# A change to a kernel

A Trainium2 kernel in raw Bass. Each change is traced through the code before it is run; then its result is given, and at the end why.

## The inputs

From the reference program:

~~~python
D_MODEL = 1024
BATCH = 1
SEQ = 256
DEPTH = 2
CONV_WIDTH = 512
CONV_HEADS = 8
CONV_HEAD_DIM = CONV_WIDTH // CONV_HEADS
CONV_K = 3
GMLP_WIDTH = 512
GMLP_HEADS = 4
GMLP_HEAD_DIM = GMLP_WIDTH // GMLP_HEADS
CHUNK = 128
MIX_WIDTH = CONV_WIDTH + GMLP_WIDTH
IN_PROJ_WIDTH = 3 * CONV_WIDTH + 2 * GMLP_WIDTH
D_FF_DENSE = 2816
N_EXPERTS = 8
TOP_K = 2
D_FF_EXPERT = 3584
N_DENSE = (DEPTH + 1) // 2
N_MOE = DEPTH // 2
ALPHA = (2 * DEPTH) ** 0.25
BETA = (8 * DEPTH) ** -0.25
LN_EPS = 1e-5
RMS_EPS = 1e-6
kernel_name = "hybrid_conv_sgu_moe_deepnorm"
_drawn_inputs = setup_inputs
def setup_inputs(seed: int = 0) -> dict:
    key = jax.random.key(seed)
    ks = jax.random.split(key, 24)
    n = jax.random.normal
    f32 = jnp.float32
    return {
        "x": n(ks[0], (BATCH, SEQ, D_MODEL), f32),
        "w_in": n(ks[1], (DEPTH, D_MODEL, IN_PROJ_WIDTH), f32) * D_MODEL ** -0.5,
        "conv_w": n(ks[2], (DEPTH, CONV_K, CONV_WIDTH), f32) * CONV_K ** -0.5,
        "v_g": 1.0 + 0.01 * n(ks[3], (DEPTH, GMLP_WIDTH), f32),
        "v_b": 0.01 * n(ks[4], (DEPTH, GMLP_WIDTH), f32),
        "w_s": n(ks[5], (DEPTH, GMLP_HEADS, CHUNK, CHUNK), f32) * CHUNK ** -0.5,
        "b_s": 1.0 + 0.01 * n(ks[6], (DEPTH, GMLP_HEADS, CHUNK), f32),
        "out_g": 1.0 + 0.01 * n(ks[7], (DEPTH, MIX_WIDTH), f32),
        "w_out": n(ks[8], (DEPTH, MIX_WIDTH, D_MODEL), f32) * (BETA * MIX_WIDTH ** -0.5),
        "ln1_g": 1.0 + 0.01 * n(ks[9], (DEPTH, D_MODEL), f32),
        "ln1_b": 0.01 * n(ks[10], (DEPTH, D_MODEL), f32),
        "ln2_g": 1.0 + 0.01 * n(ks[11], (DEPTH, D_MODEL), f32),
        "ln2_b": 0.01 * n(ks[12], (DEPTH, D_MODEL), f32),
        "w_gate": n(ks[13], (N_DENSE, D_MODEL, D_FF_DENSE), f32) * D_MODEL ** -0.5,
        "w_up": n(ks[14], (N_DENSE, D_MODEL, D_FF_DENSE), f32) * D_MODEL ** -0.5,
        "w_down": n(ks[15], (N_DENSE, D_FF_DENSE, D_MODEL), f32) * (BETA * D_FF_DENSE ** -0.5),
        "w_router": n(ks[16], (N_MOE, D_MODEL, N_EXPERTS), f32) * D_MODEL ** -0.5,
        "we_gate": n(ks[17], (N_MOE, N_EXPERTS, D_MODEL, D_FF_EXPERT), f32) * D_MODEL ** -0.5,
        "we_up": n(ks[18], (N_MOE, N_EXPERTS, D_MODEL, D_FF_EXPERT), f32) * D_MODEL ** -0.5,
        "we_down": n(ks[19], (N_MOE, N_EXPERTS, D_FF_EXPERT, D_MODEL), f32) * (BETA * D_FF_EXPERT ** -0.5),
    }
def setup_inputs(seed=0):
    import zlib
    import numpy as np
    out = dict(_drawn_inputs(seed))
    spreads = {}
    factors = {'v_g': 8.0,
     'v_b': 8.0,
     'b_s': 8.0,
     'out_g': 8.0,
     'ln1_g': 3.076,
     'ln1_b': 2.963,
     'ln2_g': 3.458,
     'ln2_b': 3.134}
    for name, (base, spread) in spreads.items():
        noise = np.random.default_rng([zlib.crc32(name.encode()), seed]).standard_normal(out[name].shape)
        drawn = base * np.exp(spread * noise) if base else spread * noise
        out[name] = __import__('jax').numpy.asarray(drawn.astype(out[name].dtype))
    for name, factor in factors.items():
        out[name] = (out[name] * factor).astype(out[name].dtype)
    return out
~~~

## The kernel

This version passes the check below. Parts that the changes do not touch are left out, as marked.

~~~python
import concourse.bass as bass
from concourse import mybir
from contextlib import ExitStack
P = 128
BANK = 512
DEPTH = 2
ALPHA = (2 * DEPTH) ** 0.25
LN_EPS = 1e-5
RMS_EPS = 1e-6
TOP_K = 2
def hybrid_trunk_kernel(nc, x_in, w_in, conv_w, v_g, v_b, w_s, b_s, out_g, w_out, ln1_g, ln1_b, ln2_g, ln2_b,
                        w_gate, w_up, w_down, w_router, we_gate, we_up, we_down, out):
# ... lines 13 to 18 left out
    ds = bass.ds
    _, TOK, D = x_in.shape
    NT = TOK // P
    KD = D // P
# ... lines 23 to 27 left out
    E = we_gate.shape[1]
    FF_D = w_gate.shape[2]
    FF_E = we_gate.shape[3]
# ... lines 31 to 35 left out
    COL = 512
    MIX = 2 * 5 + 4
    GROUPS = FF_D // HALF
    STEPS = FF_E // COL
    E_PIECES = 6 * STEPS
    DENSE_AT = MIX
    MIX1_AT = DENSE_AT + 3 * GROUPS
    MOE_AT = MIX1_AT + MIX
# ... lines 44 to 53 left out
    def step_down(s):
        return step_at(s + 1) + 4 if s < STEPS - 1 else E_PIECES - 2
    ctx = ExitStack()
    with ctx:
        def sb(name, shape, dt=f32):
            return ctx.enter_context(nc.sbuf_tensor(name, shape, dt))
        def sem(name):
            return ctx.enter_context(nc.semaphore(name))
# ... lines 62 to 69 left out
        hT_hi = sb("hT_hi", [P, 4 * TOK], f32r)
        hT_lo = sb("hT_lo", [P, 4 * TOK], f32r)
        pick = sb("pick", [P, NT, TOK], f32r)
        pickT = sb("pickT", [P, NT, TOK], f32r)
# ... lines 74 to 78 left out
        ident = sb("ident", [P, P])
        mean_conv = sb("mean_conv", [P, P])
        mean_gmlp = sb("mean_gmlp", [P, P])
        before = sb("before", [P, P])
# ... lines 83 to 108 left out
        xT_hi, xT_lo, y_hi, y_lo, xg_hi, xg_lo = (
            a[:, :].rearrange("p (k t) -> p k t", k=KD) for a in (t_hi, t_lo, a_hi, a_lo, a_hi, a_lo))
        x_hi, x_lo, ys_hi, ys_lo = (
# ... lines 112 to 123 left out
        combine = small[:, 112:128].rearrange("p (n e) -> p n e", n=NT)
# ... lines 125 to 135 left out
        LN_C = [O_G + DEPTH * KD * (1 + i) for i in range(4)]
# ... lines 137 to 139 left out
        def out_g_col(l, c):
            return chan[:, O_G + l * KD + c:O_G + l * KD + c + 1]
        def ln_col(which, l, k):
            i = LN_C[which] + l * KD + k
            return chan[:, i:i + 1]
        accp = ctx.enter_context(nc.psum_tensor("accp", [P, 4, BANK], f32))
        turn = ctx.enter_context(nc.psum_tensor("turn", [P, 4, BANK], f32))
        acc_half = accp[:, :, :].rearrange("p b (c s) -> p (b c) s", c=2)
        turn_half = turn[:, :, :].rearrange("p b (c s) -> p (b c) s", c=2)
        def tile_sum(n):
            return accp[:, 2 * n:2 * n + 2, :].rearrange("p b c -> p (b c)")
        slot_filled = [sem(f"slot_filled{i}") for i in range(RING)]
        low_affine = [sem(f"low_affine{n}") for n in range(NT)]
        high_affine = [sem(f"high_affine{n}") for n in range(NT)]
        x1_product, x1_affine = sem("x1_product"), sem("x1_affine")
        vrows_reloaded, ln_reloaded = sem("vrows_reloaded"), sem("ln_reloaded")
        hi_done, split_done, piece_used = sem("hi_done"), sem("split_done"), sem("piece_used")
        x_loaded, ws_loaded, chan_loaded, vrows_loaded, bs_loaded, ln_loaded, wr_loaded = (
            sem(n) for n in ("x_loaded", "ws_loaded", "chan_loaded", "vrows_loaded", "bs_loaded", "ln_loaded",
                             "wr_loaded"))
        ident_zero, ident_ready, consts_ready, before_ones, ws_masked, mean_conv_ready = (
            sem(n) for n in ("ident_zero", "ident_ready", "consts_ready", "before_ones", "ws_masked",
                             "mean_conv_ready"))
        x_transposed, ws_transposed, chan_transposed = sem("x_transposed"), sem("ws_transposed"), sem("chan_transposed")
        wsT_ready, chan_ready, xT_hi_ready, xT_ready = (
            sem(n) for n in ("wsT_ready", "chan_ready", "xT_hi_ready", "xT_ready"))
        z_done, v_gelu, v_var, v_rstd, v_ready, cg_ready, q_ready, zb_ready, y_conv_raw = (
            sem(n) for n in ("z_done", "v_gelu", "v_var", "v_rstd", "v_ready", "cg_ready", "q_ready", "zb_ready",
                             "y_conv_raw"))
        u_gelu, y_gmlp_raw, conv_squared, gmlp_squared = (
            sem(n) for n in ("u_gelu", "y_gmlp_raw", "conv_squared", "gmlp_squared"))
        conv_mean, gmlp_mean, rms_log, rms_ready, y_normed, y_hi_ready, y_ready = (
            sem(n) for n in ("conv_mean", "gmlp_mean", "rms_log", "rms_ready", "y_normed", "y_hi_ready", "y_ready"))
        sum_done, ln_var, ln_rstd, ln_coef, ln_norm, x_affine, affine_step = (
            sem(n) for n in ("sum_done", "ln_var", "ln_rstd", "ln_coef", "ln_norm", "x_affine", "affine_step"))
        silu_ready, h_whole, h_hi_ready, h_ready = (sem(n) for n in ("silu_ready", "h_whole", "h_hi_ready", "h_ready"))
# ... lines 176 to 183 stand in the diff
        out_ready, out_written, dve_step = sem("out_ready"), sem("out_written"), sem("dve_step")
        def upto(p, e=0):
# ... lines 186 to 191 stand in the diff
            def load(p, src, e=0):
                if p >= RING:
                    sp.wait_ge(split_done, upto(p - RING, e))
                dst = raw[:, p % RING, :].rearrange("p (k f) -> p k f", k=src.shape[1])
                sp.dma_start(dst, src).then_inc(slot_filled[p % RING], 16)
            def columns(w, c0):
                return w[:, c0:c0 + HALF].rearrange("(k p) f -> p k f", p=P)
            def rows(w, r0):
                return w[r0:r0 + HALF, :].rearrange("(j p) d -> p j d", p=P)
            def mixer(at, l, between):
                for i, c0 in enumerate((CW, 2 * CW, 3 * CW + GW, 0, 3 * CW)):
                    for half in range(2):
                        load(at + 2 * i + half, columns(w_in[l], c0 + half * HALF))
                    between(i)
                for i in range(4):
                    load(at + 10 + i, rows(w_out[l], i * HALF))
            def small_inputs(i):
                if i == 0:
                    sp.dma_start(ws_raw, w_s.rearrange("l h t s -> t (l h) s")).then_inc(ws_loaded, 16)
                if i == 1:
                    for j, a in enumerate((v_g, v_b)):
# ... lines 213 to 215 left out
                if i == 4:
                    for j, a in enumerate((ln1_g, ln1_b)):
# ... lines 218 to 227 left out
            with sp.Fori(0, E) as e:
                wg, wu, wd = (w[0, ds(e, 1)].rearrange("o (k p) f -> p (o k) f", p=P) for w in (we_gate, we_up, we_down))
                for s in range(STEPS + 1):
                    if s < STEPS:
                        for i, w in enumerate((wg, wu)):
                            for half in range(2):
                                load(MOE_AT + step_at(s) + 2 * i + half,
                                     w[:, half * KD // 2:(half + 1) * KD // 2, s * COL:(s + 1) * COL], e)
                    if s:
                        for half in range(2):
                            j0 = 4 * (s - 1) + 2 * half
                            load(MOE_AT + step_down(s - 1) + half, wd[:, j0:j0 + 2, :], e)
# ... lines 240 to 244 left out
        def _(pool):
            nc.gpsimd.memset(ident[:], 0.0).then_inc(ident_zero, 1)
# ... lines 247 to 268 left out
            def layer_norm(number, following):
# ... lines 270 to 272 left out
                for n in range(NT if number < 2 else 1):
                    pool.wait_ge(x_transposed, transposed(number + 1, n))
                    nc.gpsimd.tensor_tensor(x[:, n, :], x[:, n, :], ln_rows[:, 0, :],
                                            ALU.mult).then_inc(affine_step, 1)
                    pool.wait_ge(affine_step, NT * number + n + 1)
                    nc.gpsimd.tensor_tensor(x[:, n, :], x[:, n, :], ln_rows[:, 1, :], ALU.add).then_inc(x_affine, 1)
# ... lines 279 to 294 left out
            for n in range(NT):
                pool.wait_ge(x_lo_ready, n + 1)
                nc.gpsimd.tensor_scalar(x[:, n, :], x[:, n, :], ALPHA, None, ALU.mult).then_inc(acc_added, 1)
# ... lines 298 to 300 left out
        def _(act):
# ... lines 302 to 308 left out
            def split_hi(p, e=0):
                act.wait_ge(slot_filled[p % RING], e * (16 * TURNS) + 16 * (p // RING + 1))
                if p >= PARTS:
                    act.wait_ge(piece_used, upto(p - PARTS, e))
                nc.scalar.copy(w_hi[:, p % PARTS, :], raw[:, p % RING, :]).then_inc(hi_done, 1)
            def splits(first, last, e=0):
                for p in range(first, last + 1):
                    split_hi(p, e)
            def used(p, e=0):
                act.wait_ge(piece_used, upto(p, e))
            def round_xT(build, n, half, source):
                nc.scalar.copy(xT_hi[:, 4 * half:4 * half + 4, n * P:(n + 1) * P], source).then_inc(xT_hi_ready, 1)
# ... lines 321 to 334 left out
            def normalise(number):
                for n in range(NT):
                    act.wait_ge(ln_coef, NT * number + n + 1)
                    for half in range(2):
                        cols = slice(half * D // 2, (half + 1) * D // 2)
# ... lines 340 to 346 left out
            for l in range(DEPTH):
                at = l * MIX1_AT
                for i in range(2):
                    used(at + i)
                    nc.scalar.copy(cg[:, 2 * i:2 * i + 2, :],
                                   turn_half[:, 4 + 2 * i:6 + 2 * i, :]).then_inc(cg_ready, 1)
                    split_hi(at + 3 + i)
                splits(at + 5, at + 7)
                for n in range(NT):
                    used(at + 5)
                    nc.scalar.activation(v[:, n, :], accp[:, n, :], ACT.Gelu).then_inc(v_gelu, 1)
# ... lines 358 to 389 left out
                roots(1, gmlp_mean, turn_half[:, 4:8, :], zb2)
                round_y(1)
                splits(at + 13, at + 14)
                if l == 0:
# ... lines 394 to 396 left out
                    splits(at + 15, at + 16)
                    for j in range(GROUPS):
                        if 0 < j < GROUPS - 1:
                            split_hi(dense_gate(j + 1))
                        used(dense_up(j))
                        nc.scalar.activation(silu_buf[:, j % 2], turn_half[:, 4 * (j % 2):4 * (j % 2) + 2, :],
# ... lines 403 to 408 left out
                        nc.scalar.copy(h_hi[:, j % 2], h_buf[:, j % 2]).then_inc(h_hi_ready, 1)
# ... lines 410 to 413 left out
                    splits(MIX1_AT + 1, MIX1_AT + 2)
                else:
                    normalise(2)
                    transposed_hi(3, 0, 1)
                    splits(MOE_AT + 1, MOE_AT + 2)
            act.wait_ge(gap_ready, 1)
            nc.scalar.activation(exp_gap, gap, ACT.Exp).then_inc(gap_exp, 1)
            for n in range(NT):
                act.wait_ge(x1_affine if n else x_affine, 1 if n else NT * 2 + 1)
                nc.scalar.copy(x_hi[:, n, :], x[:, n, :]).then_inc(x_hi_ready, 1)
            act.wait_ge(counts_ready, 1)
            def expert(e, tiles):
                def split_e(first, last):
                    splits(MOE_AT + first, MOE_AT + last, e)
                def silu_step(s):
                    used(MOE_AT + step_at(s) + 1, e)
                    if tiles == 1:
                        nc.scalar.activation(silu_e[:, s % 2, :], turn[:, 2 * (s % 2), :],
                                             ACT.Silu).then_inc(e_silu, 1)
                    else:
                        nc.scalar.activation(silu_e, turn[:, 0:4:2, :], ACT.Silu).then_inc(e_silu, 1)
                def round_h(s):
                    act.wait_ge(e_hT, e * STEPS + (s + 1))
                    if tiles == 1:
                        nc.scalar.copy(hT_hi[:, (s % 2) * BANK:(s % 2 + 1) * BANK],
                                       accp[:, 2 + s % 2, :]).then_inc(e_hT_hi, 1)
# ... lines 440 to 452 stand in the diff
                for s in range(1, STEPS):
                    b = step_at(s)
                    split_e(b, b + 3)
                    silu_step(s)
                    if tiles == 1:
                        round_h(s - 1)
# ... lines 459 to 478 stand in the diff
            def step(ins):
                steps[0] += 1
                ins.then_inc(dve_step, 1)
                dve.wait_ge(dve_step, steps[0])
            def rest_of(out, whole, hi):
                return nc.vector.tensor_tensor(out, whole, hi.bitcast(f32), ALU.subtract)
            def split_lo(p, e=0):
                dve.wait_ge(hi_done, upto(p, e))
                rest_of(w_lo[:, p % PARTS, :], raw[:, p % RING, :], w_hi[:, p % PARTS, :]).then_inc(split_done, 1)
            def splits(first, last, e=0):
                for p in range(first, last + 1):
                    split_lo(p, e)
            def used(p, e=0):
                dve.wait_ge(piece_used, upto(p, e))
            def rest_of_xT(build, n, half, source):
                dve.wait_ge(xT_hi_ready, transposed(build, n, half))
                at = slice(n * P, (n + 1) * P)
                rest_of(xT_lo[:, 4 * half:4 * half + 4, at], source,
                        xT_hi[:, 4 * half:4 * half + 4, at]).then_inc(xT_ready, 1)
            def transposed_rest(build, which, l):
                for n in range(NT):
                    at = slice(n * P, (n + 1) * P)
                    for half in range(n, 2):
                        dve.wait_ge(x_transposed, transposed(build, n, half))
                        for k in range(4):
                            i = 4 * half + k
                            last = nc.vector.tensor_scalar(xT[:, i, at], turn[:, 2 * n + half, k * P:(k + 1) * P],
                                                           ln_col(which, l, i), ln_col(which + 1, l, i),
                                                           ALU.mult, ALU.add)
# ... lines 508 to 519 left out
            def coefficients(number, n):
                dve.wait_ge(ln_rstd, NT * number + n + 1)
                nc.vector.scalar_tensor_tensor(out=shift[:, n:n + 1], in0=mv[n][:, 0:1], scalar=-1.0,
                                               in1=rstd[:, 2 + n:3 + n], op0=ALU.mult, op1=ALU.mult).then_inc(ln_coef, 1)
            def layer_norm(number, last_piece):
                for n in range(NT):
                    if number:
                        dve.wait_ge(x_affine, NT * (number - 1) + n + 1)
                    for half in range(2):
# ... lines 529 to 532 left out
                        cols = slice(half * BANK, (half + 1) * BANK)
# ... lines 534 to 541 left out
            def choose(e):
# ... lines 543 to 545 left out
                last.then_inc(pick_ready, 1)
# ... lines 547 to 555 left out
            for l in range(DEPTH):
# ... lines 557 to 559 left out
                if l == 0:
                    dve.wait_ge(chan_transposed, 1)
                    nc.vector.tensor_copy(chan[:], accp[:, 1, 0:N_CHAN]).then_inc(chan_ready, 1)
# ... lines 563 to 565 left out
                for i in range(2):
# ... lines 567 to 569 left out
                    nc.vector.tensor_tensor(q[:, 2 * i:2 * i + 2, 2:], turn_half[:, 2 * i:2 * i + 2, :],
                                            cg[:, 2 * i:2 * i + 2, :], ALU.mult).then_inc(q_ready, 1)
# ... lines 572 to 578 left out
                for k in range(1, TAPS):
                    for c in range(CB):
                        last = nc.vector.scalar_tensor_tensor(out=conv[:, c, :], in0=q[:, c, k:k + TOK],
# ... lines 582 to 586 left out
                for n in range(NT):
# ... lines 588 to 593 left out
                    nc.vector.tensor_tensor(v[:, n, :], v[:, n, :], v_rows[:, 1, :], ALU.add).then_inc(v_ready, 1)
                    if n == 0:
                        split_lo(at + 8)
                for i in range(2):
                    used(at + 6 + i)
                    nc.vector.tensor_tensor(y[:, 2 * i:2 * i + 2, :], turn_half[:, 4 + 2 * i:6 + 2 * i, :],
                                            conv[:, 2 * i:2 * i + 2, :], ALU.mult).then_inc(y_conv_raw, 1)
                splits(at + 9, at + 11)
                def over_rms(group, buf):
                    c0 = CB * group
                    for i in range(2):
                        dve.wait_ge(rms_ready, 4 * l + 2 * group + i + 1)
                        for c in (2 * i, 2 * i + 1):
                            last = nc.vector.scalar_tensor_tensor(out=y[:, c0 + c, :], in0=y[:, c0 + c, :],
# ... lines 608 to 610 left out
                def rest_of_y(group):
                    c0 = CB * group
                    dve.wait_ge(y_hi_ready, 2 * l + group + 1)
                    rest_of(y_lo[:, c0:c0 + CB, :], y[:, c0:c0 + CB, :], y_hi[:, c0:c0 + CB, :]).then_inc(y_ready, 1)
# ... lines 615 to 618 left out
                for i in range(2):
                    for n in range(NT):
                        last = nc.vector.tensor_tensor(zb[:, 2 * i:2 * i + 2, n, :],
# ... lines 622 to 626 left out
                for i in range(2):
                    dve.wait_ge(u_gelu, 2 * l + i + 1)
                    nc.vector.tensor_tensor(y[:, CB + 2 * i:CB + 2 * i + 2, :], y[:, CB + 2 * i:CB + 2 * i + 2, :],
                                            zb2[:, 2 * i:2 * i + 2, :], ALU.mult).then_inc(y_gmlp_raw, 1)
# ... lines 631 to 635 left out
                if l == 0:
# ... lines 637 to 639 left out
                    for j in range(GROUPS):
# ... lines 641 to 643 left out
                        nc.vector.tensor_tensor(h_buf[:, j % 2], turn_half[:, 4 * (j % 2) + 2:4 * (j % 2) + 4, :],
                                                silu_buf[:, j % 2], ALU.mult).then_inc(h_whole, 1)
# ... lines 646 to 650 left out
                        rest_of(h_lo[:, j % 2], h_buf[:, j % 2], h_hi[:, j % 2]).then_inc(h_ready, 1)
# ... lines 652 to 656 left out
                else:
# ... lines 658 to 660 left out
                    nc.vector.tensor_tensor(x[:, 1, :], x[:, 1, :], ln_rows[:, 0, :], ALU.mult).then_inc(x1_product, 1)
                    dve.wait_ge(x1_product, 1)
                    nc.vector.tensor_tensor(x[:, 1, :], x[:, 1, :], ln_rows[:, 1, :], ALU.add).then_inc(x1_affine, 1)
# ... lines 664 to 666 left out
            step(nc.vector.tensor_copy(logits, accp[:, 0, 0:NT * E].rearrange("p (n e) -> p n e", n=NT)))
            for values, peak, chosen in ((logits, top, first_oh), (rest, top2, second_oh)):
                if values is rest:
                    step(nc.vector.scalar_tensor_tensor(out=rest, in0=first_oh, scalar=-3.0e38, in1=logits,
                                                        op0=ALU.mult, op1=ALU.add))
                step(nc.vector.tensor_reduce(peak, values, X, ALU.max))
                step(nc.vector.tensor_tensor(tmp_e, values, bcast(peak), ALU.is_equal))
                step(nc.vector.tensor_tensor(tmp_e, tmp_e, rank[:], ALU.mult))
                step(nc.vector.tensor_reduce(best, tmp_e, X, ALU.max))
                step(nc.vector.tensor_tensor(chosen, tmp_e, bcast(best), ALU.is_equal))
            nc.vector.tensor_tensor(mask, first_oh, second_oh, ALU.add).then_inc(mask_ready, 1)
            nc.vector.tensor_tensor(gap, top2, top, ALU.subtract).then_inc(gap_ready, 1)
            splits(MOE_AT + 1, MOE_AT + 2)
# ... lines 680 to 682 left out
            step(nc.vector.tensor_tensor(g_second, exp_gap, g_first, ALU.mult))
            nc.vector.tensor_tensor(combine, first_oh, bcast(g_first), ALU.mult)
            step(nc.vector.tensor_tensor(tmp_e, second_oh, bcast(g_second), ALU.mult))
            step(nc.vector.tensor_tensor(combine, combine, tmp_e, ALU.add))
            dve.wait_ge(pos_done, 1)
            nc.vector.tensor_copy(count_i[:], accp[0:1, 1, NT * E:(NT + 1) * E]).then_inc(counts_ready, 1)
            nc.vector.memset(slot_of[:, :, E:E + 1], -1000.0)
            step(nc.vector.scalar_tensor_tensor(out=slot_of[:, :, 0:E],
                                                in0=accp[:, 1, 0:NT * E].rearrange("p (n e) -> p n e", n=NT),
                                                scalar=1000.0, in1=mask, op0=ALU.add, op1=ALU.mult))
            step(nc.vector.tensor_scalar_add(slot_of[:, :, 0:E], slot_of[:, :, 0:E], -1000.0))
            choose(0)
            for n in range(NT):
                dve.wait_ge(x_hi_ready, n + 1)
                rest_of(x_lo[:, n, :], x[:, n, :], x_hi[:, n, :]).then_inc(x_lo_ready, 1)
            dve.wait_ge(counts_ready, 1)
            def expert(e, tiles):
                def split_e(first, last):
                    splits(MOE_AT + first, MOE_AT + last, e)
                def times_up(s):
                    dve.wait_ge(e_silu, e * STEPS + (s + 1))
                    used(MOE_AT + step_at(s) + 3, e)
                    if tiles == 1:
                        nc.vector.tensor_tensor(h_e[:, s % 2, :], turn[:, 2 * (s % 2) + 1, :], silu_e[:, s % 2, :],
                                                ALU.mult).then_inc(e_h, 1)
                    else:
                        nc.vector.tensor_tensor(h_e, turn[:, 1:4:2, :], silu_e, ALU.mult).then_inc(e_h, 1)
                def rest_of_h(s):
                    dve.wait_ge(e_hT_hi, e * STEPS + (s + 1))
                    if tiles == 1:
                        at = slice((s % 2) * BANK, (s % 2 + 1) * BANK)
                        rest_of(hT_lo[:, at], accp[:, 2 + s % 2, :], hT_hi[:, at]).then_inc(e_hT_lo, 1)
# ... lines 715 to 723 stand in the diff
                    rest_of_h(0)
                for s in range(1, STEPS):
                    b = step_at(s)
                    if tiles == 1:
                        if s == 1:
                            split_e(b, b + 1)
                            times_up(0)
                            split_e(b + 2, b + 3)
                        else:
                            times_up(s - 1)
                            split_e(b, b + 3)
                        rest_of_h(s - 1)
                    else:
                        split_e(b, b + 3)
                    if s == 1:
                        choose(e + 1)
                    split_e(b + 4, b + 5)
                    if tiles == 2:
                        times_up(s)
# ... lines 743 to 768 stand in the diff
                dve.wait_ge(ln_rstd, NT * 3 + n + 1)
                step(nc.vector.tensor_scalar(x[:, n, :], x[:, n, :], mv[n][:, 0:1], rstd[:, 2 + n:3 + n],
                                             ALU.subtract, ALU.mult))
                step(nc.vector.tensor_tensor(x[:, n, :], x[:, n, :], ln_rows[:, 0, :], ALU.mult))
                nc.vector.tensor_tensor(x[:, n, :], x[:, n, :], ln_rows[:, 1, :], ALU.add).then_inc(out_ready, 1)
        @block.tensor
        def _(pe):
            def split(p, e=0):
                pe.wait_ge(split_done, upto(p, e))
                return w_hi[:, p % PARTS, :], w_lo[:, p % PARTS, :]
            def split_columns(p):
                return [a.rearrange("p (k f) -> p k f", k=KD) for a in split(p)]
            def split_rows(p, e=0):
                return [a.rearrange("p (j d) -> p j d", j=2) for a in split(p, e)]
            def product(to, left, right, start, stop, **group):
                (lh, ll), (rh, rl) = left, right
                nc.tensor.matmul(to, lh, rh, start=start, stop=False, **group)
                nc.tensor.matmul(to, lh, rl, start=False, stop=False, **group)
                return nc.tensor.matmul(to, ll, rh, start=False, stop=stop, **group)
            def transpose_x(build):
                for n in range(NT):
                    for half in range(2):
                        if build:
                            pe.wait_ge(ln_norm, transposed(build - 1, n, half))
                        for k in range(4):
                            cols = slice((4 * half + k) * P, (4 * half + k + 1) * P)
                            last = nc.tensor.transpose(turn[:, 2 * n + half, k * P:(k + 1) * P], x[:, n, cols],
                                                       ident[:])
                        last.then_inc(x_transposed, 1)
            def two_blocks(p, to, build=None):
                wh, wl = split_columns(p)
                for b in range(2):
                    at = slice(b * P, (b + 1) * P)
                    for k in range(KD):
                        if build is not None and b == 0 and k in (0, KD // 2):
                            pe.wait_ge(xT_ready, transposed(build, NT - 1, 2 * k // KD))
                        last = product(to[:, b, :], (wh[:, k, at], wl[:, k, at]), (xT_hi[:, k, :], xT_lo[:, k, :]),
                                       k == 0, k == KD - 1)
                last.then_inc(piece_used, 1)
            def two_rows(p, left, first, last_one, between=None):
                wd = split_rows(p)
                for n in range(NT):
                    for half in range(2):
                        for j in range(2):
                            cols = slice(half * BANK, (half + 1) * BANK)
                            last = product(accp[:, 2 * n + half, :], [a[:, j, n * P:(n + 1) * P] for a in left],
                                           [a[:, j, cols] for a in wd], first and j == 0, last_one and j == 1)
# ... lines 816 to 819 left out
                last.then_inc(piece_used, 1)
# ... lines 821 to 823 left out
            for l in range(DEPTH):
# ... lines 825 to 827 left out
                if l == 0:
                    pe.wait_ge(chan_loaded, 16 * 6)
                    nc.tensor.transpose(accp[:, 1, 0:N_CHAN], chan_rows[:],
                                        ident[0:N_CHAN, 0:N_CHAN]).then_inc(chan_transposed, 1)
# ... lines 832 to 840 left out
                for half in range(2):
# ... lines 842 to 847 left out
                    last.then_inc(piece_used, 1)
# ... lines 849 to 856 left out
                for b in range(2):
                    pe.wait_ge(conv_squared, 2 * l + b + 1)
                    nc.tensor.matmul(accp[:, b, :], mean_conv[:], conv_sq[:, 2 * b:2 * b + 2, :].rearrange(
# ... lines 860 to 863 left out
                for h in range(HEADS):
                    for n in range(NT):
                        last = nc.tensor.matmul(acc_half[:, CB + h, n * P:(n + 1) * P], v[:, n, h * P:(h + 1) * P],
                                                wsT[:, l * HEADS + h, :], start=True, stop=True)
                last.then_inc(z_done, 1)
                two_blocks(at + 9, turn_half[:, 2:4, :])
                def gmlp_means():
                    for b in range(2):
                        pe.wait_ge(gmlp_squared, 2 * l + b + 1)
                        nc.tensor.matmul(turn[:, 2 + b, :], mean_gmlp[:], gmlp_sq[:, 2 * b:2 * b + 2, :].rearrange(
# ... lines 874 to 883 left out
                for j in range(GROUPS + 1):
                    if j < GROUPS:
                        for i, p in enumerate((dense_gate(j), dense_up(j))):
                            two_blocks(p, turn_half[:, 4 * (j % 2) + 2 * i:4 * (j % 2) + 2 * i + 2, :],
# ... lines 888 to 893 left out
            pe.wait_ge(wr_loaded, 16)
            for n in range(NT):
                pe.wait_ge(low_affine[n], 3)
                pe.wait_ge(high_affine[n], 3)
                for k in range(KD):
                    last = nc.tensor.matmul(accp[:, 0, n * E:(n + 1) * E], xT[:, k, n * P:(n + 1) * P], wr[:, k, :],
                                            start=(k == 0), stop=(k == KD - 1))
            last.then_inc(logits_done, 1)
            pe.wait_ge(mask_ready, 1)
            nc.tensor.matmul(accp[:, 1, 0:E], before[:], mask[:, 0, :], start=True, stop=True)
            nc.tensor.matmul(accp[:, 1, E:2 * E], before[:], mask[:, 1, :], start=True, stop=False)
            nc.tensor.matmul(accp[:, 1, E:2 * E], ones[:], mask[:, 0, :], start=False, stop=True)
            nc.tensor.matmul(accp[:, 1, 2 * E:3 * E], ones[:], mask[:, 0, :], start=True, stop=False)
# ... lines 907 to 919 stand in the diff
                        to = accp[:, 2 + s % 2, :] if tiles == 1 else turn[:, 2 * o, :]
                        src = h_e[:, s % 2 if tiles == 1 else o, :]
                        for b in range(COL // P):
                            last = nc.tensor.transpose(to[:, b * P:(b + 1) * P], src[:, b * P:(b + 1) * P], ident[:])
                    last.then_inc(e_hT, 1)
# ... lines 925 to 940 stand in the diff
                        w = [a.rearrange("p (k f) -> p k f", k=KD // 2) for a in split(p, e)]
                        for o in range(tiles):
                            to = turn[:, 2 * (s % 2 if tiles == 1 else o) + which, :]
                            for kk in range(KD // 2):
                                k = half * (KD // 2) + kk
# ... lines 946 to 991 stand in the diff
                    expert(e, 2)
                with pe.Else():
                    expert(e, 1)
_INS = ["x", "w_in", "conv_w", "v_g", "v_b", "w_s", "b_s", "out_g", "w_out", "ln1_g", "ln1_b", "ln2_g", "ln2_b",
        "w_gate", "w_up", "w_down", "w_router", "we_gate", "we_up", "we_down"]
def kernel(**inputs):
    import numpy as np
    import concourse.bacc as bacc
    from concourse.bass_utils import run_bass_kernel_spmd
    nc = bacc.Bacc("TRN2", target_bir_lowering=False, num_devices=1)
    arrays, args = {}, []
    for name in _INS:
        a = np.ascontiguousarray(inputs[name])
# ... lines 1005 to 1011 left out
~~~

## The check

Each version is built for the chip and then run in the instruction-level simulator with its race detector on. The run must end, and the outputs must be finite and agree with the reference within bounds. A version can fail by a data race, a semaphore race, a deadlock, NaN or inf, wrong values, a read of memory that it has not written, or a refusal by the build. The simulator fills memory that was never written with NaN and refuses most reads of bytes that still belong to an earlier tile. The race detector takes semaphore waits and drains, with what follows from them, as order. Queue order serves between TensorE's matmuls and transposes, except in the row-tile case below; on another engine it does not order a compute instruction's write after an earlier compute instruction's read, whatever the distance. It also counts as data races, when nothing orders them, two engines on one PSUM bank and 32-partition quadrant, reads included; two matmuls from different row tiles of one tiling mode into one bank and quadrant; and two Pool instructions in which different Q7 cores both read or both write the same 16 partitions, the cores being counted from each operand's start partition. A wait on an engine's compute instruction covers its earlier compute instructions. Most reads of SBUF or PSUM bytes last written under another tensor's name are refused, padding included.

## Change 1, to the kernel above

~~~diff
--- before.py
+++ after.py
@@ -176,8 +176,9 @@
         logits_done, gap_ready, gap_exp, mask_ready, pos_done, counts_ready, pick_ready, x_hi_ready, x_lo_ready = (
             sem(n) for n in ("logits_done", "gap_ready", "gap_exp", "mask_ready", "pos_done", "counts_ready",
                              "pick_ready", "x_hi_ready", "x_lo_ready"))
-        gathered, xg_hi_ready, xg_lo_ready, pick_transposed, pickT_ready = (
-            sem(n) for n in ("gathered", "xg_hi_ready", "xg_lo_ready", "pick_transposed", "pickT_ready"))
+        gathered, xg_hi_ready, xg_lo_ready, half_summed = (
+            sem(n) for n in ("gathered", "xg_hi_ready", "xg_lo_ready", "half_summed"))
+        slots_written, slots_read = sem("slots_written"), sem("slots_read")
         e_silu, e_h, e_hT, e_hT_hi, e_hT_lo, ys_hi_ready, ys_ready, scattered, acc_added = (
             sem(n) for n in ("e_silu", "e_h", "e_hT", "e_hT_hi", "e_hT_lo", "ys_hi_ready", "ys_ready", "scattered",
                              "acc_added"))
@@ -186,6 +187,17 @@
             return e * E_PIECES + (p + 1)
         def transposed(build, n, half=1):
             return 2 * (NT * build + n) + half + 1
+        def added(e):
+            return e * (2 * NT) + NT
+        def out_half(hi, lo, tiles, half):
+            if tiles == 2:
+                return [a[:, :, half * BANK:(half + 1) * BANK] for a in (ys_hi, ys_lo)]
+            at = (1 - half) * BANK
+            return [a[:, at:at + BANK].unsqueeze(1) for a in (hi, lo)]
+        def acc_half_tile(banks):
+            return accp[:, banks:banks + 2, :].rearrange("p b (k t) -> p (b k) t", t=P)
+        def first_slots(banks):
+            return turn[:, banks:banks + 2, :].rearrange("p b (k t) -> p (b k) t", t=P)
         block = ctx.enter_context(nc.Block())
         @block.sync
         def _(sp):
@@ -440,13 +452,18 @@
                     else:
                         nc.scalar.copy(hT_hi[:, :].rearrange("p (o f) -> p o f", o=2),
                                        turn[:, 0:4:2, :]).then_inc(e_hT_hi, 1)
-                act.wait_ge(gathered, e * 2 + 1)
-                nc.scalar.copy(xg_hi[:, :, 0:tiles * P], (turn_half if tiles == 2 else turn[:, 0:2, :].rearrange(
-                    "p b (k t) -> p (b k) t", t=P))).then_inc(xg_hi_ready, 1)
-                act.wait_ge(pick_transposed, e + 1)
-                nc.scalar.copy(pickT[:, 0:tiles, :], accp[:, 2, 0:tiles * TOK].rearrange(
-                    "p (o t) -> p o t", o=tiles)).then_inc(pickT_ready, 1)
+                if tiles == 2:
+                    act.wait_ge(slots_written, e * 2 + 1)
+                    nc.scalar.copy(xg_hi[:, :, P:], acc_half_tile(0))
+                    nc.scalar.copy(xg_lo[:, :, P:], acc_half_tile(2)).then_inc(slots_read, 1)
+                    act.wait_ge(slots_written, e * 2 + 2)
+                    nc.scalar.copy(pickT[:], accp[:, 2, :].rearrange("p (o t) -> p o t", o=2)).then_inc(slots_read, 1)
                 split_e(3, 3)
+                if tiles == 1:
+                    for n in range(NT):
+                        act.wait_ge(slots_written, e * 2 + n + 1)
+                        nc.scalar.copy(pickT[:, 0, n * P:(n + 1) * P],
+                                       accp[:, 2, n * P:(n + 1) * P]).then_inc(slots_read, 1)
                 silu_step(0)
                 if tiles == 2:
                     round_h(0)
@@ -459,20 +476,34 @@
                     split_e(b + 4, b + 5)
                     if tiles == 2:
                         round_h(s)
-                split_e(E_PIECES - 2, E_PIECES - 1)
+                split_e(E_PIECES - 2, E_PIECES - 2)
                 if tiles == 1:
                     round_h(STEPS - 1)
-                used(MOE_AT + E_PIECES - 1, e)
-                nc.scalar.copy(ys_hi[:, 0:tiles, :], accp[:, 0:2 * tiles, :].rearrange(
-                    "p (o b) c -> p o (b c)", o=tiles)).then_inc(ys_hi_ready, 1)
+                split_e(E_PIECES - 1, E_PIECES - 1)
+                with act.If(e < E - 1):
+                    split_e(E_PIECES, E_PIECES + 1)
+                for half in range(2):
+                    if half == 0:
+                        act.wait_ge(half_summed, e + 1)
+                    else:
+                        used(MOE_AT + E_PIECES - 1, e)
+                    nc.scalar.copy(out_half(hT_hi, hT_lo, tiles, half)[0],
+                                   accp[:, half:2 * tiles:2, :]).then_inc(ys_hi_ready, 1)
+                if tiles == 2:
+                    act.wait_ge(scattered, e * 2 + 2)
+                first_tokens(e + 1)
+                with act.If(e < E - 1):
+                    split_e(E_PIECES + 2, E_PIECES + 2)
+            def first_tokens(e):
+                act.wait_ge(gathered, e * 2 + 1)
+                nc.scalar.copy(xg_hi[:, :, 0:P], first_slots(0)).then_inc(xg_hi_ready, 1)
+            first_tokens(0)
             with act.Fori(0, E) as e:
                 many = act.value_load(count_i[0:1, ds(e, 1)], min_val=0, max_val=TOK)
                 with act.If(many > P):
                     expert(e, 2)
                 with act.Else():
                     expert(e, 1)
-                with act.If(e < E - 1):
-                    splits(MOE_AT + E_PIECES, MOE_AT + E_PIECES + 2, e)
         @block.vector
         def _(dve):
             steps = [0]
@@ -715,9 +746,6 @@
                     else:
                         lo, hi = (a[:, :].rearrange("p (o f) -> p o f", o=2) for a in (hT_lo, hT_hi))
                         rest_of(lo, turn[:, 0:4:2, :], hi).then_inc(e_hT_lo, 1)
-                dve.wait_ge(gathered, e * 2 + 2)
-                nc.vector.tensor_copy(xg_lo[:, :, 0:tiles * P], (acc_half if tiles == 2 else turn[:, 2:4, :].rearrange(
-                    "p b (k t) -> p (b k) t", t=P))).then_inc(xg_lo_ready, 1)
                 split_e(3, 3)
                 if tiles == 2:
                     times_up(0)
@@ -743,26 +771,40 @@
                         rest_of_h(s)
                 if tiles == 1:
                     times_up(STEPS - 1)
-                split_e(E_PIECES - 2, E_PIECES - 1)
+                split_e(E_PIECES - 2, E_PIECES - 2)
                 if tiles == 1:
                     rest_of_h(STEPS - 1)
-                dve.wait_ge(ys_hi_ready, e + 1)
-                rest_of(ys_lo[:, 0:tiles, :], accp[:, 0:2 * tiles, :].rearrange("p (o b) c -> p o (b c)", o=tiles),
-                        ys_hi[:, 0:tiles, :]).then_inc(ys_ready, 1)
+                split_e(E_PIECES - 1, E_PIECES - 1)
+                with dve.If(e < E - 1):
+                    split_e(E_PIECES, E_PIECES + 1)
+                for half in range(2):
+                    dve.wait_ge(ys_hi_ready, e * 2 + half + 1)
+                    hi, lo = out_half(hT_hi, hT_lo, tiles, half)
+                    rest_of(lo, accp[:, half:2 * tiles:2, :], hi).then_inc(ys_ready, 1)
+                if tiles == 2:
+                    dve.wait_ge(scattered, e * 2 + 2)
+                first_tokens(e + 1)
+                with dve.If(e < E - 1):
+                    split_e(E_PIECES + 2, E_PIECES + 2)
+            def first_tokens(e):
+                dve.wait_ge(gathered, e * 2 + 2)
+                nc.vector.tensor_copy(xg_lo[:, :, 0:P], first_slots(2)).then_inc(xg_lo_ready, 1)
+            first_tokens(0)
             with dve.Fori(0, E) as e:
                 many = dve.value_load(count_i[0:1, ds(e, 1)], min_val=0, max_val=TOK)
                 with dve.If(many > P):
                     expert(e, 2)
                 with dve.Else():
                     expert(e, 1)
-                with dve.If(e < E - 1):
-                    splits(MOE_AT + E_PIECES, MOE_AT + E_PIECES + 2, e)
-                dve.wait_ge(acc_added, e * NT + NT)
-                for n in range(NT):
-                    dve.wait_ge(scattered, e * NT + n + 1)
-                    nc.vector.scalar_tensor_tensor(out=x[:, n, :], in0=tile_sum(n), scalar=combine[:, n, ds(e, 1)],
-                                                   in1=x[:, n, :], op0=ALU.mult, op1=ALU.add).then_inc(acc_added, 1)
-            dve.wait_ge(acc_added, NT * (E + 1))
+                dve.wait_ge(acc_added, added(e))
+                for half in range(2):
+                    dve.wait_ge(scattered, e * 2 + half + 1)
+                    cols = slice(half * BANK, (half + 1) * BANK)
+                    for n in range(NT):
+                        nc.vector.scalar_tensor_tensor(out=x[:, n, cols], in0=accp[:, 2 * n + half, :],
+                                                       scalar=combine[:, n, ds(e, 1)], in1=x[:, n, cols],
+                                                       op0=ALU.mult, op1=ALU.add).then_inc(acc_added, 1)
+            dve.wait_ge(acc_added, added(E))
             dve.wait_ge(ln_reloaded, 32 * 3)
             for n in range(NT):
                 statistics(x[:, n, :], n, 2 + n, D, LN_EPS, ln_var)
@@ -907,13 +949,24 @@
             nc.tensor.matmul(accp[:, 1, 2 * E:3 * E], ones[:], mask[:, 1, :], start=False, stop=True).then_inc(pos_done, 1)
             pe.wait_ge(counts_ready, 1)
             pe.wait_ge(x_lo_ready, NT)
+            def gather(e, part, to, first_slot):
+                for k in range(KD):
+                    for n in range(NT):
+                        last = nc.tensor.matmul(to[:, k, :], part[:, n, k * P:(k + 1) * P],
+                                                pick[:, n, first_slot:first_slot + P], start=(n == 0), stop=(n == NT - 1))
+                return last
+            def gather_first(e):
+                pe.wait_ge(pick_ready, e + 1)
+                gather(e, x_hi, first_slots(0), 0).then_inc(gathered, 1)
+                gather(e, x_lo, first_slots(2), 0).then_inc(gathered, 1)
             def expert(e, tiles):
-                def gather(part, to):
-                    for k in range(KD):
-                        for n in range(NT):
-                            last = nc.tensor.matmul(to[:, k, :], part[:, n, k * P:(k + 1) * P], pick[:, n, 0:tiles * P],
-                                                    start=(n == 0), stop=(n == NT - 1))
-                    last.then_inc(gathered, 1)
+                def transpose_pick():
+                    for n in range(NT):
+                        for o in range(tiles):
+                            last = nc.tensor.transpose(accp[:, 2, o * TOK + n * P:o * TOK + (n + 1) * P],
+                                                       pick[:, n, o * P:(o + 1) * P].bitcast(f32), ident[:])
+                        if tiles == 1 or n == NT - 1:
+                            last.then_inc(slots_written, 1)
                 def transpose_h(s):
                     pe.wait_ge(e_h, e * STEPS + (s + 1))
                     for o in range(tiles):
@@ -925,16 +978,31 @@
                 def down(s):
                     pe.wait_ge(e_hT_lo, e * STEPS + (s + 1))
                     for half in range(2):
-                        wd = split_rows(MOE_AT + step_down(s) + half, e)
+                        p = MOE_AT + step_down(s) + half
+                        if s == STEPS - 1 and half:
+                            down_last(p)
+                            continue
+                        wd = split_rows(p, e)
                         for j in range(2):
-                            b = 2 * half + j
                             for o in range(tiles):
-                                at = (s % 2 if tiles == 1 else o) * BANK + b * P
                                 for c in range(2):
-                                    last = product(accp[:, 2 * o + c, :], [a[:, at:at + P] for a in (hT_hi, hT_lo)],
-                                                   [a[:, j, c * BANK:(c + 1) * BANK] for a in wd],
-                                                   s == 0 and b == 0, s == STEPS - 1 and b == 3)
+                                    last = down_product(s, half, wd, j, o, c)
                         last.then_inc(piece_used, 1)
+                        if tiles == 1 and s == STEPS - 2 and half == 0:
+                            transpose_h(STEPS - 1)
+                def down_product(s, half, wd, j, o, c):
+                    b = 2 * half + j
+                    at = (s % 2 if tiles == 1 else o) * BANK + b * P
+                    return product(accp[:, 2 * o + c, :], [a[:, at:at + P] for a in (hT_hi, hT_lo)],
+                                   [a[:, j, c * BANK:(c + 1) * BANK] for a in wd],
+                                   s == 0 and b == 0, s == STEPS - 1 and b == 3)
+                def down_last(p):
+                    wd = split_rows(p, e)
+                    for c in range(2):
+                        for j in range(2):
+                            for o in range(tiles):
+                                last = down_product(STEPS - 1, 1, wd, j, o, c)
+                        last.then_inc(piece_used if c else half_summed, 1)
                 def half_step(s, which):
                     for half in range(2):
                         p = MOE_AT + step_at(s) + 2 * which + half
@@ -946,46 +1014,41 @@
                                 last = product(to, [a[:, k, o * P:(o + 1) * P] for a in (xg_hi, xg_lo)],
                                                [a[:, kk, :] for a in w], k == 0, k == KD - 1)
                         last.then_inc(piece_used, 1)
-                pe.wait_ge(pick_ready, e + 1)
-                if tiles == 1:
-                    gather(x_hi, turn[:, 0:2, :].rearrange("p b (k t) -> p (b k) t", t=P))
-                    gather(x_lo, turn[:, 2:4, :].rearrange("p b (k t) -> p (b k) t", t=P))
-                    pe.wait_ge(acc_added, e * NT + NT)
-                else:
-                    gather(x_hi, turn_half)
-                    pe.wait_ge(acc_added, e * NT + NT)
-                    gather(x_lo, acc_half)
-                    pe.wait_ge(xg_lo_ready, e + 1)
-                for o in range(tiles):
-                    for n in range(NT):
-                        last = nc.tensor.transpose(accp[:, 2, o * TOK + n * P:o * TOK + (n + 1) * P],
-                                                   pick[:, n, o * P:(o + 1) * P].bitcast(f32), ident[:])
-                last.then_inc(pick_transposed, 1)
                 pe.wait_ge(xg_hi_ready, e + 1)
                 pe.wait_ge(xg_lo_ready, e + 1)
-                pe.wait_ge(pickT_ready, e + 1)
+                if tiles == 2:
+                    pe.wait_ge(acc_added, added(e))
+                    gather(e, x_hi, acc_half_tile(0), P)
+                    gather(e, x_lo, acc_half_tile(2), P).then_inc(slots_written, 1)
+                    pe.wait_ge(slots_read, e * 2 + 1)
+                    transpose_pick()
                 for s in range(STEPS):
                     half_step(s, 0)
+                    if s == 0 and tiles == 1:
+                        pe.wait_ge(acc_added, added(e))
+                        transpose_pick()
                     if s and tiles == 1:
                         transpose_h(s - 1)
                     half_step(s, 1)
+                    if s == 0:
+                        pe.wait_ge(slots_read, e * 2 + 2)
                     if s:
                         down(s - 1)
                     if tiles == 2:
                         transpose_h(s)
                         pe.wait_ge(e_hT_lo, e * STEPS + (s + 1))
-                if tiles == 1:
-                    transpose_h(STEPS - 1)
                 down(STEPS - 1)
-                pe.wait_ge(ys_ready, e + 1)
-                for n in range(NT):
-                    for half in range(2):
+                gather_first(e + 1)
+                for half in range(2):
+                    pe.wait_ge(ys_ready, e * 2 + half + 1)
+                    for n in range(NT):
                         for o in range(tiles):
-                            for i, part in enumerate((ys_hi, ys_lo)):
+                            for i, part in enumerate(out_half(hT_hi, hT_lo, tiles, half)):
                                 last = nc.tensor.matmul(accp[:, 2 * n + half, :], pickT[:, o, n * P:(n + 1) * P],
-                                                        part[:, o, half * BANK:(half + 1) * BANK],
-                                                        start=(o == 0 and i == 0), stop=(o == tiles - 1 and i == 1))
+                                                        part[:, o, :], start=(o == 0 and i == 0),
+                                                        stop=(o == tiles - 1 and i == 1))
                     last.then_inc(scattered, 1)
+            gather_first(0)
             with pe.Fori(0, E) as e:
                 many = pe.value_load(count_i[0:1, ds(e, 1)], min_val=0, max_val=TOK)
                 with pe.If(many > P):
~~~

### Trace

1. Hunks in order.
- Semaphores: `pick_transposed` and `pickT_ready` go; `half_summed`, `slots_written`, `slots_read` come.
- Helpers: `added`, `out_half` (for one tile, halves of `hT_hi`/`hT_lo`), `acc_half_tile` (accp pairs), `first_slots` (turn pairs).
- ACT head: copies into `xg_*[:, :, P:]` and `pickT`.
- ACT tail: splits moved, `ys` copy per half, `first_tokens(e + 1)`.
- DVE head: `xg_lo` copy removed.
- DVE tail: the same moves; accumulation into `x` per half.
- PE: `gather`, `gather_first`, `transpose_pick`.
- PE `down`: `down_last`; `transpose_h(6)` moved earlier.
- PE body: new order; scatter per half.

2. Constants. STEPS = 3584/512 = 7, E_PIECES = 42, NT = 2, E = 8. From `split_e(b, b + 3)` and `split_e(b + 4, b + 5)`, step s holds pieces 0-3 for s = 0 and starts at 4, 10, ..., 34. down(5) uses pieces 38 and 39, down(6) uses 40 and 41. PARTS is left out; the prologue `splits(MOE_AT + 1, MOE_AT + 2)` followed by `split_e(3, 3)` implies 3. RING is left out. Counts average 512/8 = 64, so `tiles == 1` is the branch expected to run. It is traced first.

3. Counts per expert. `slots_written` rises by 2 in both branches (one tile: once per n; two tiles: gather plus n = 1). `slots_read`, `ys_hi_ready`, `ys_ready` and `scattered` rise by 2, `half_summed` by 1. `acc_added` starts at 2 from Pool and gains 4: added(0) = 2, added(3) = 14, added(8) = 34, all reached. `gathered` is 2 after `gather_first(0)`, and the last trip waits 17 and 18 against 9 calls × 2. `gather_first(8)` waits `pick_ready` 9; `choose(0)` plus eight `choose(e + 1)` give 9, and `slot_of[:, :, E:E + 1]` is memset. The counts agree.

4. Can the one-tile tail deadlock? PE: down(5) half 0 (piece 38), then `transpose_h(6)` waiting `e_h` 7. DVE at s = 6 runs `times_up(5)`, splits 34-37, `rest_of_h(5)`, splits 38-39, `times_up(6)`. Split 39 needs ACT's, which waits `piece_used` for 36, issued before down(5). `times_up(6)` needs piece 37 and `silu_step(6)`, both earlier. So `e_h` reaches 7. ACT split 40 waits piece 37, `round_h(6)` waits `e_hT` 7, split 41 waits piece 38, splits 42 and 43 wait pieces 39 and 40. PE piece 40 needs `e_hT_lo` 7 and split 40, which DVE issues before split 41. No cycle forms. Split 44 waits piece 41 and comes last.

5. Early `transpose_h(6)` writes accp bank 2. Its last readers were `round_h(4)` and `rest_of_h(4)`, covered by the `e_hT_lo` wait in down(4). down(5) accumulates in banks 0 and 1, so its bits are untouched. `round_h(6)` overwrites `hT_hi[0:512]`, last read by down(4), which `e_hT` 7 covers as an earlier PE instruction.

6. `down_last`: c = 0 finishes bank 0 and raises `half_summed`; c = 1 finishes bank 1 and raises `piece_used`. For each c the last product has b = 3, so `stop` is set. ACT reads bank 0 while PE writes bank 1, and the Trainium skill, "PSUM — Partial Sum Buffer", states that different banks run clean. DVE reads bank `half` only after `ys_hi_ready`, so ACT and DVE never share it.

7. Is the reuse of `hT` safe? Half 0 lands at `at = 512`, the s-odd slot, last read by down(5); `half_summed` covers it. Half 1 lands at 0, read by down(6); `used(MOE_AT + E_PIECES - 1, e)` covers it. DVE's `hT_lo` writes follow `ys_hi_ready`, which carries both. The next expert's `round_h(0)` waits `e_hT`, issued on PE after the scatter. Shapes: `accp[:, half:2:2, :]` is [128, 1, 512], matching the unsqueezed slice.

8. `gather_first(e + 1)` writes all four turn banks after down(6). Bank 0 was read by `silu_step(6)`, bank 1 by `times_up(6)`, banks 2-3 at s = 5; PE waited `e_h` 7, which follows all of them. Groups k are sequential, 128 columns each, each opened with `start`, so no two groups are open in one bank. ACT reads turn 0-1, DVE turn 2-3. PE waits `xg_hi_ready` and `xg_lo_ready` before half_step rewrites turn. `xg[:, :, 0:P]` was last read by half_step(6), covered by `gathered`.

9. `pick`: is `choose(e + 1)` at s = 1 ordered after PE's reads? Its body, lines 543-545, is left out. On DVE it follows `rest_of_h(0)`, whose `e_hT_hi` wait follows `transpose_h(0)`, after `transpose_pick` on PE. `gather_first(e + 1)` reads precede the next expert's transposes, so `choose(e + 2)` is ordered too.

10. Scatter. Half 0 writes banks 0 and 2 after `ys_ready` 2e+1; bank 2's reader `rest_of_h(6)` is covered. Half 1 writes banks 1 and 3 after 2e+2. DVE reads 0 and 2 after `scattered` 2e+1, beside PE on 1 and 3. The next PE write to accp waits `added(e)`. The four `x` updates touch disjoint bytes, and `dve.wait_ge(acc_added, added(e))` orders them after the previous expert's.

11. `transpose_pick`, one tile. PE issues n = 0 into `accp[:, 2, 0:128]` and raises `slots_written` to 1, since `tiles == 1` raises it every n. It then issues n = 1 into `accp[:, 2, 128:256]` with no wait. ACT, after `split_e(3, 3)`, waits `slots_written` ≥ 1 and reads `accp[:, 2, 0:128]`. Is that read ordered against the n = 1 transpose? The wait covers n = 0 and earlier PE work only. PE's `slots_read` wait comes after `half_step(0, 1)`, later than the transpose. `split_hi(3)` waits piece 0, earlier than both transposes. Nothing orders the pair: TensorE writes and ScalarE reads bank 2 on all 128 partitions. The same page of the Trainium skill says disjoint columns of one bank and quadrant still collide, and the check counts this as a data race. ACT's `split_hi(3)` is released by piece 0, so ACT is likely parked on the wait when n = 0 completes, with n = 1 in flight. This happens at e = 0 if its count is at most 128.

12. Semaphore side of the same place: the wait for 1 can see 1 or 2, both from PE in program order, and either covers n = 0. `e * 2 + 2` on `slots_read` covers both copies before `transpose_h(0)` at s = 1 writes bank 2. `pickT` is rewritten after `slots_written`, later on PE than the previous scatter.

13. Two tiles, briefly. `slots_written` 2e+2 follows all four transposes, so ACT reads bank 2 alone; down(0) follows the `slots_read` wait. Aliasing of `ys` with `xg` sits in lines left out; the `scattered` wait precedes `first_tokens`.

14. Weighing. Counts, liveness and the other bank uses close in steps 3-10. Step 11 leaves an unordered PE write and ACT read on accp bank 2 in the branch these inputs should take, met early in expert 0, before any tail code. The remaining doubt is whether the detector needs overlap in simulated time, and whether the build accepts the nested `If`. The forecast is a data race by PSUM bank conflict.

Verdict before the run: it fails with a data race (chance of passing: 14 in 100).

### Result

The version failed with a data race.

~~~text
PsumBankConflict: PSUM bank conflict (core 0): Activation READ(accp) and the earlier PE WRITE(accp) both use PSUM bank 2, partitions 0-31, and nothing orders them: the earlier instruction is PE instruction #2648 and engine Activation is only synchronized with PE instructions through #2647.
Prior Instruction I-6868 :  PE Matmult out=[dt.float32@accp_set+1152:[[2048, 128], [1, 128]]] in=[dt.float32@ident_set:[[128, 128], [1, 128]], dt.float32@pick_set+256:[[512, 128], [1, 128]]] start_tensor_calc=True stop_tensor_calc=True is_transpose=True tile_size=(128, 128) tile_position=(0, 0)  update:S[slots_written]++1
Current Instruction I-1273 : ACT TensorCopy wait:S[slots_written]>=R[Activation_tmp_1270] out=[dt.float32r@pickT_set:[[512, 128], [1, 128]]] in=[dt.float32@accp_set+1024:[[2048, 128], [1, 128]]]  update:S[slots_read]++1
~~~

## Trying a fix

Step 11 found this fault: PE instruction #2648, the `n = 1` transpose to `accp_set+1152`, is unordered with ACT's `pickT` read at `accp_set+1024` in bank 2; ACT knows PE only through #2647. Both transposes must precede either read. Waiting for count 2 supplies that without another bank.

~~~diff
--- before.py
+++ after.py
@@ -461,6 +461,6 @@
                 split_e(3, 3)
                 if tiles == 1:
+                    act.wait_ge(slots_written, e * 2 + 2)
                     for n in range(NT):
-                        act.wait_ge(slots_written, e * 2 + n + 1)
                         nc.scalar.copy(pickT[:, 0, n * P:(n + 1) * P],
                                        accp[:, 2, n * P:(n + 1) * P]).then_inc(slots_read, 1)
~~~

The wait now covers both `slots_written` increments, hence both transposes. PE next writes bank 2 only after `slots_read` reaches `e * 2 + 2`. Both copies still increment it, so counts stay equal. The transposes need pieces 0 and 1 and `added(e)`, none of which waits on these copies, so no deadlock forms. The printed tail closes by hand; left-out aliases and tail races hidden by this early stop remain the risk. Chance of passing: 83 in 100.

The patched version passed the check.

The run confirms the patched version, which was not run on a chip. The patch cures the fault: ACT's first copy follows both transposes. It gives up the overlap of the first `pickT` copy with the n = 1 transpose. "Both transposes must precede either read" is too strong: n = 1 could use bank 3, behind the same `added(e)` wait, or PE could wait for the first copy.

## Why change 1 failed

The deciding rule is in the check and in the Trainium skill, "PSUM — Partial Sum Buffer": two engines may not use one bank and quadrant unordered, even on disjoint columns. Before the change `pick_transposed` was raised on the last transpose only, and ACT waited for it.

On a chip (not run), an overlap would raise `PSUM_COLLISION`, and that page says colliding reads mostly return wrong data.

The trace in hindsight. The forecast was right. Step 11 decided it.

The result settles the doubts of step 14. The build accepted the nested `If`, and the message rests on missing order, not on overlap in time. It does not say which expert was running. The patched version passed, so no second fault was hidden behind the first in what the check runs.

Step 2 inferred `PARTS` and the values of `step_at`, whose definitions are left out, and steps 4 and 11 used them. Step 9 (the body of `choose`) and step 13 (aliasing of `ys`) also rested partly on left-out lines.

To carry over. When a semaphore raised once after a group of TensorE writes to PSUM is changed to rise after each write, check whether the first reader shares a bank and quadrant with the writes still to come. Disjoint columns do not separate them.
